# A change to a kernel

A Trainium2 kernel in raw Bass. Each change is traced through the code before it is run; then its result is given, and at the end why.

## The inputs

From the reference program:

~~~python
D_MODEL = 1024
BATCH = 1
SEQ = 256
DEPTH = 2
CONV_CH = D_MODEL // 2
CONV_WIDTH = 31
SB_HEADS = 8
SB_HEAD_DIM = 64
SB_WIDTH = SB_HEADS * SB_HEAD_DIM
Q_BLOCK = 128
EV_IN = 2 * CONV_CH + 3 * SB_WIDTH
EV_OUT_IN = CONV_CH + SB_WIDTH
LRU_WIDTH = D_MODEL
LRU_BLOCKS = 8
LRU_BLOCK_SIZE = LRU_WIDTH // LRU_BLOCKS
LRU_CONV_WIDTH = 4
LRU_C = 8.0
N_GROUPS = 4
EXPERTS_PER_GROUP = 4
N_EXPERTS = N_GROUPS * EXPERTS_PER_GROUP
TOP_K = 2
GROUP_SCORE_K = 2
D_FF_EXPERT = 512
MOE_BLOCK = 128
N_EVEN = (DEPTH + 1) // 2
N_ODD = DEPTH // 2
EPS = 1e-6
GRID_W = 64
CTX_LEN = 256
HEAD_DIM = 64
BLOCK = 128
WINDOW = 128
A_HEADS = 4
A_KV_HEADS = 2
B_HEADS = 4
B_KV_HEADS = 2
C_HEADS = 8
C_Q_RANK = 256
C_KV_RANK = 128
C_NOPE_DIM = 64
C_ROPE_DIM = 32
C_V_DIM = 64
D_MIX = (A_HEADS + B_HEADS) * HEAD_DIM + C_HEADS * C_V_DIM
D_FF = 4 * D_MODEL
ROPE_THETA = 10000.0
NORM_EPS = 1e-6
NEG_INF = -1e30
DEEPNORM_ALPHA = (2 * DEPTH) ** 0.25
DEEPNORM_BETA = (8 * DEPTH) ** -0.25
def setup_inputs(seed=0):
    out = dict(first_inputs(seed))
    for name, value in second_inputs(seed + 1).items():
        if name != "x":
            out[name + "_2"] = value
    return out
def setup_inputs(seed=0):
    import zlib
    import numpy as np
    out = dict(_drawn_inputs(seed))
    spreads = {}
    factors = {'ev_dw_b': 3.266,
     'ev_ln_g': 3.429,
     'ev_ln_b': 5.492,
     'ev_q_g': 2.865,
     'ev_k_g': 4.342,
     'od_conv_b': 2.675,
     'od_rg_b': 8.0,
     'od_ig_b': 4.665,
     'ctx_2': 6.501,
     'c_ctx_2': 2.748,
     'b_mod_2': 7.107,
     'sink_a_2': 64.0,
     'q_norm_b_2': 8.0,
     'k_norm_b_2': 8.0,
     'mla_q_norm_2': 8.0,
     'mla_kv_norm_2': 8.0,
     'w_uq_2': 5.377,
     'w_uk_2': 5.838}
    for name, (base, spread) in spreads.items():
        noise = np.random.default_rng([zlib.crc32(name.encode()), seed]).standard_normal(out[name].shape)
        drawn = base * np.exp(spread * noise) if base else spread * noise
        out[name] = __import__('jax').numpy.asarray(drawn.astype(out[name].dtype))
    for name, factor in factors.items():
        out[name] = (out[name] * factor).astype(out[name].dtype)
    return out
~~~

## The kernel

This version passes the check below. Parts that the changes do not touch are left out, as marked.

~~~python
import math
from contextlib import ExitStack
import numpy as np
import concourse.bass as bass
from concourse import mybir
# ... lines 6 to 44 stand in the diff
    ("evq", 1), ("evk", 1), ("odw", 32), ("odb", 8), ("rgb", 8), ("igb", 8), ("lam", 8),
# ... lines 46 to 49 left out
POFF = {}
_o = 0
for _n, _w in PARAMS:
    POFF[_n] = (_o, _w)
# ... lines 54 to 60 stand in the diff
for _n, _w in CONSTS:
    COFF[_n] = (_o, _w)
    _o += _w
NCON = _o
def constants():
    c = np.zeros((P, NCON), np.float32)
    def put(name, a):
        o, w = COFF[name]
        c[:a.shape[0], o:o + a.shape[1]] = a
    i, j = np.arange(P)[:, None], np.arange(P)[None, :]
    put("ident", (i == j).astype(np.float32))
    put("ones", np.ones((P, P), np.float32))
    put("blk64", (i // 64 == j // 64).astype(np.float32))
# ... lines 74 to 79 stand in the diff
    for m in range(P):
# ... lines 81 to 108 left out
class Tok:
    def __init__(self, sem, val):
        self.sem, self.val = sem, val
class Queue:
    def __init__(self, sem):
        self.sem, self.n, self.q, self.last, self.pending = sem, 0, [], None, []
    def __call__(self, fn, *after, sig=True):
        self.q.append((self.pending + list(after), fn, sig))
        self.pending = []
        if sig:
            self.n += 1
# ... lines 120 to 126 stand in the diff
                    continue
                if isinstance(t, (list, tuple)):
                    wait(t)
# ... lines 130 to 140 stand in the diff
class Turn:
    def __init__(self, slots):
        self.slots, self.i = slots, -1
    def take(self):
        self.i = (self.i + 1) % len(self.slots)
        return self.slots[self.i]
def build(nc, d):
    F32 = mybir.dt.float32
    ALU = mybir.AluOpType
# ... lines 150 to 156 stand in the diff
        ring = sb("ring", NSLOT * CW)
        XXt = sb("XX", 8 * 512)
# ... lines 159 to 165 stand in the diff
        WORK = 20480
        work = sb("work", WORK)
        bank = [ctx.enter_context(nc.psum_tensor(f"bank{i}", [P, 512], F32)) for i in range(8)]
        slot_sem = [ctx.enter_context(nc.semaphore(f"s_slot{i}")) for i in range(NSLOT)]
        s_in = ctx.enter_context(nc.semaphore("s_in"))
        s_out = ctx.enter_context(nc.semaphore("s_out"))
        T = Queue(ctx.enter_context(nc.semaphore("s_pe")))
        V = Queue(ctx.enter_context(nc.semaphore("s_dve")))
        A = Queue(ctx.enter_context(nc.semaphore("s_act")))
        G = Queue(ctx.enter_context(nc.semaphore("s_pool")))
        XX = XXt[:, :].rearrange("p (k n) -> p k n", k=8)
        HH = HHt[:, :].rearrange("p (k n) -> p k n", k=8)
        def par_(name, i=0, n=1, rows=slice(0, P)):
            o, w = POFF[name]
            return par[rows, o + i:o + i + n]
        def con_(name, rows=slice(0, P), a=0, b=None):
            o, w = COFF[name]
            return con[rows, o + a:o + (w if b is None else b)]
        def tt(E, out, a, b, op, *after):
            return E(lambda e: e.tensor_tensor(out, a, b, op), *after)
        def ts(E, out, a, s1, s2, op0, op1, *after):
            if s2 is None:
                return E(lambda e: e.tensor_scalar(out, a, s1, None, op0), *after)
            return E(lambda e: e.tensor_scalar(out, a, s1, s2, op0, op1), *after)
        def stt(out, a, s, b, op0, op1, *after):
            return V(lambda e: e.scalar_tensor_tensor(out=out, in0=a, scalar=s, in1=b, op0=op0, op1=op1), *after)
        def cp(E, out, a, *after):
            return E(lambda e: e.tensor_copy(out, a), *after)
        def act(out, a, f, *after, scale=1.0, bias=0.0, accum=None):
            if accum is None:
                return A(lambda e: e.activation(out, a, f, bias=bias, scale=scale), *after)
            return A(lambda e: e.activation(out, a, f, bias=bias, scale=scale, accum_out=accum), *after)
        def mm(out, l, r, start, stop, *after, sig=False, skip=False):
            return T(lambda e: e.matmul(out, l, r, start=start, stop=stop, skip_group_check=skip), *after, sig=sig)
        def mms(out, pairs, *after):
            for i, (l, r) in enumerate(pairs):
                t = mm(out, l, r, i == 0, i == len(pairs) - 1, *(after if i == 0 else ()), sig=i == len(pairs) - 1)
            return t
        def tp(out, a, *after, sig=False):
            n = a.shape[0]
            return T(lambda e: e.transpose(out, a, con_("ident", slice(0, n), 0, n)), *after, sig=sig)
# ... lines 207 to 213 left out
        def bc(ap, n):
            return ap.unsqueeze(1).broadcast_to([ap.shape[0], n, ap.shape[1]])
        class Chunk:
            def __init__(self, i):
                self.slot, self.released = i % NSLOT, None
                self.ready = Tok(slot_sem[self.slot], 16 * (i // NSLOT + 1))
# ... lines 220 to 254 stand in the diff
        MW = 2560
        def rms_mod(x, gname, mod, s0, t_mod, t_x):
# ... lines 257 to 268 left out
        H1 = HH[:, :, 0:256]
        O1 = HH[:, :, 256:512]
        def moe(l, mod, t_h):
            w = [MW]
            def wk(n):
                w[0] += n
                return work[:, w[0] - n:w[0]]
            bR = bank[0]
# ... lines 277 to 283 stand in the diff
            ge = lambda ap: ap.rearrange("p (g e f) -> p g e f", e=4, f=4)
            lt = con_("lt").rearrange("p (e f) -> p e f", e=4)
# ... lines 286 to 295 left out
            t_s = act(sc, bR[:, 0:32], ACT.Sigmoid, t)
            t_b = tt(V, bi.rearrange("p (a e) -> p a e", a=2), sc.rearrange("p (a e) -> p a e", a=2), bc(par_("rb", 0, 16), 2), ADD, t_s)
            t_t = rank_below(g4(top), g4(bi), 8, 2, t_b)
# ... lines 299 to 369 stand in the diff
                return work[:, w[0] - n:w[0]]
            up = wk(4 * 286).rearrange("p (c n) -> p c n", c=4)
            cv = wk(1024).rearrange("p (c n) -> p c n", c=4)
            qT = wk(1024).rearrange("p (c n) -> p c n", c=4)
            kT = wk(1024).rearrange("p (c n) -> p c n", c=4)
# ... lines 375 to 381 stand in the diff
                ck = chunk("evin", j)
                b = bs.take()
                for m in range(2):
# ... lines 385 to 390 stand in the diff
                b = bs.take()
# ... lines 392 to 398 left out
                tu = tt(V, up[:, 2 * j:2 * j + 2, 30:286], sg[:, 2 * j:2 * j + 2, :],
# ... lines 400 to 405 stand in the diff
            sq = [sqw[:, 0:2, :], sqw[:, 2:4, :]]
            rs = [sqw[:, 4:6, :], sqw[:, 6:8, :]]
            use = [[], []]
            for n, (dst, gain) in enumerate(((qT, gq), (kT, par_("evk")))):
                for j in range(2):
# ... lines 411 to 420 left out
                    t2 = mms(b2.t[:, :], [(con_("blk64"), sq[i].rearrange("p m n -> p (m n)"))], ta, b2.free)
# ... lines 422 to 424 left out
                    tv = stt(dst[:, 2 * j:2 * j + 2, :], pv, gain, sq[i], MUL, MUL, tv, t_gq)
# ... lines 426 to 431 stand in the diff
                b = bs.take()
# ... lines 433 to 435 left out
                ck.released = t
# ... lines 437 to 453 stand in the diff
            ob = Turn([Slot(bank[i]) for i in (5, 6)])
# ... lines 455 to 461 left out
            S_, B_ = {}, {}
            o_end = [None]
            pair = {}
            for i in range(10):
                if i < 8:
# ... lines 467 to 475 left out
                    a.free = z.free = [tv]
# ... lines 477 to 483 stand in the diff
                    s, ts_ = S_[h]
# ... lines 485 to 497 left out
                if i >= 2:
# ... lines 499 to 507 left out
                    if h % 2 == 1:
# ... lines 509 to 519 stand in the diff
            t2 = mms(b[:, 256:512], [(con_("ones"), sq4[:, k, :]) for k in range(4)], tq)
            t2 = act(rstd, b[:, 256:512], ACT.Sqrt, t2, scale=1.0 / 512, bias=EPS)
            t2 = vrecip(mu, rstd, t2)
            t2 = tt(V, cv, cv, bc(mu, 4), MUL, t2)
            t_o = []
# ... lines 525 to 533 stand in the diff
                for m in range(2):
                    t = mms(b.t[:, 256 * m:256 * m + 256], [(ck.view(8)[:, k, P * m:P * m + P], src[:, k, :]) for k in range(8)],
                            ck.ready, b.free, t_src)
                ck.released = t
                for m in range(2):
                    o_ = 2 * j + m
# ... lines 540 to 547 stand in the diff
                return work[:, w[0] - n:w[0]]
# ... lines 549 to 568 left out
            t = ts(V, sm(9), lam, 0.0, 8.0, MIN, MUL, t)
# ... lines 570 to 576 stand in the diff
                b = bs.take()
# ... lines 578 to 586 left out
                else:
                    ta = act(xp[:, c:c + 2, 3:259], pv, ACT.Copy, t)
                    for m in range(2):
                        n = c + m
                        tv = ts(V, xc[:, n, :], xp[:, n, 0:256], par_("odw", 4 * n), par_("odb", n), MUL, ADD, ta, t0)
                        for q in range(1, 4):
# ... lines 593 to 598 stand in the diff
            for n in range(8):
# ... lines 600 to 602 left out
                t_r.append(act(rr[:, n, :], b.t[:, 0:256], ACT.Sigmoid, t, bias=par_("rgb", n)))
# ... lines 604 to 609 stand in the diff
                ta = act(th[:, n, :], rr[:, n, :], ACT.Tanh, t_r[n], t_ls, scale=ls8[:, n:n + 1])
# ... lines 611 to 621 left out
        def mix2(l, mod, t_mod, t_x):
            last = l == 1
            w = [0]
            def wk(n):
                w[0] += n
                return work[:, w[0] - n:w[0]]
# ... lines 628 to 741 left out
            R = slice(64, 96)
# ... lines 743 to 813 left out
            SM, PT = {}, {}
# ... lines 815 to 922 left out
        def gated(dst, src, mod, j, n, ends, t, tmp_slot):
# ... lines 924 to 928 left out
            tv = stt(dst[:, 0:n], dst[:, 0:n], ALPHA, s.t[:, 0:n], MUL, ADD, ta)
# ... lines 930 to 939 stand in the diff
            tmp = Turn([Slot(work[:, 512 * i:512 * i + 512]) for i in range(2)])
            ends = []
            for j in range(4):
# ... lines 943 to 947 left out
                ck.released = t
            join()
            t_x = ln_res(n, None, "l1g", "l1b", l, ends)
            s1 = m1t[:, 16:32].rearrange("p (k n) -> p k n", n=2)
            t = ts(V, s1, mod[:, 32:40, :], 1.0, None, ADD, None)
            t_h = []
            for k in range(8):
                for q in range(n // 256):
                    c = slice(256 * q, 256 * q + 256)
                    t_h.append(ts(V, HH[:, k, c], XX[:, k, c], s1[:, k, q:q + 1], mod[:, 24 + k, q:q + 1], MUL, ADD, t, t_x[k]))
            join()
            F = work[:, 0:8192].rearrange("p (f n) -> p f n", f=16)
# ... lines 960 to 966 stand in the diff
                for j in range(8):
                    ck = chunk("fc1", l, 8 * f + j)
                    for m in range(2):
# ... lines 970 to 974 left out
                        tv = tt(V, F[:, 2 * j + m, 0:n], s.t[:, 0:n], s.t[:, 0:n], MUL, ta, t_f2)
# ... lines 976 to 981 stand in the diff
                    b = bs.take()
# ... lines 983 to 988 left out
                    else:
                        s = tmp.take()
                        tv = tt(V, s.t[:, 0:n], b.t[:, 0:n], Yc[:, o_, 0:n], ADD, t, t_yc[o_], s.free)
# ... lines 992 to 1025 stand in the diff
            for dst, src in loads:
                sp.dma_start(dst, src).then_inc(s_in, 16)
            for i, ck in enumerate(chunks):
                if i >= NSLOT:
                    r = chunks[i - NSLOT].released
                    sp.wait_ge(r.sem, r.val)
                sp.dma_start(ck.t, d["ws"][i]).then_inc(slot_sem[ck.slot], 16)
            for t in t_x:
                sp.wait_ge(t.sem, t.val)
# ... lines 1035 to 1040 left out
        def _(dve):
            V.emit(dve)
        @block.scalar
        def _(a):
            A.emit(a)
# ... lines 1046 to 1052 stand in the diff
        return a.T
# ... lines 1054 to 1056 left out
    X = {k: f(v) for k, v in x.items()}
    def one(key):
# ... lines 1059 to 1088 left out
        if n == "fc1":
            return tiles(X["w_fc1_2"][key[1]], 256 * key[2], 256 * key[2] + 256)
# ... lines 1091 to 1097 stand in the diff
        if key[0] == "win" and key[2] == 5:
# ... lines 1099 to 1102 left out
    par = np.zeros((P, NPAR), np.float32)
    def put(name, a):
        o, w = POFF[name]
        par[:, o:o + w] = a
# ... lines 1107 to 1137 left out
    xT = np.ascontiguousarray(X["x"][0].T.reshape(8, P, 256).transpose(1, 0, 2))
    cT = np.ascontiguousarray(X["ctx_2"][0].T.reshape(8, P, 256).transpose(1, 0, 2))
    return {"ws": ws, "par": par, "con": constants(), "xT": xT, "cT": cT}
def kernel(**inputs):
    import concourse.bacc as _bacc
# ... lines 1143 to 1154 stand in the diff
~~~

## The check

Each version is built for the chip and then run in the instruction-level simulator with its race detector on. The run must end, and the outputs must be finite and agree with the reference within bounds. A version can fail by a data race, a semaphore race, a deadlock, NaN or inf, wrong values, a read of memory that it has not written, or a refusal by the build. The simulator fills memory that was never written with NaN and refuses most reads of bytes that still belong to an earlier tile.

## Change 1, to the kernel above

~~~diff
--- before.py
+++ after.py
@@ -6,39 +6,10 @@
 P = 128
 CW = 2048
 NSLOT = 10
+NCHUNK = 24 * 4 + 14 + 13 + 2 * 96 + 2 * 44
+CAP = 64
 EPS = 1e-6
 ALPHA = 4.0 ** 0.25
-def weight_plan():
-    plan = []
-    def mod(l):
-        plan.extend(("mod", l, k, g) for k in range(8) for g in range(3))
-    def mod2(l):
-        plan.extend(("mod2", l, k, g) for k in range(8) for g in range(3))
-    def moe(l):
-        for e in range(17):
-            if e < 16:
-                for j in range(2):
-                    plan.extend((("w1", l, e, j), ("w3", l, e, j)))
-            if e > 0:
-                plan.extend(("w2", l, e - 1, j) for j in range(2))
-    mod(0)
-    plan.extend(("evin", j) for j in range(10))
-    plan.extend(("evout", j) for j in range(4))
-    moe(0)
-    mod(1)
-    plan.extend(("odin", j) for j in range(8))
-    plan.append(("rgig",))
-    plan.extend(("odout", j) for j in range(4))
-    moe(1)
-    for l in range(2):
-        mod2(l)
-        plan.extend(("win", l, j) for j in range(6))
-        plan.extend((("uq", l), ("ukv", l)))
-        plan.extend(("wout", l, j) for j in range(4))
-        for f in range(2):
-            plan.extend(("fc1", l, 8 * f + j) for j in range(8))
-            plan.extend(("fc2", l, f, d) for d in range(8))
-    return plan
 PARAMS = [
     ("c", 8), ("c2", 8), ("cc2", 8), ("mod_b0", 48), ("mod_b1", 48), ("b_mod0", 48), ("b_mod1", 48),
     ("mixg0", 8), ("mixg1", 8), ("ffng0", 8), ("ffng1", 8), ("dww", 124), ("dwb", 4), ("lng", 4), ("lnb", 4),
@@ -54,7 +25,7 @@
     _o += _w
 NPAR = _o
 CONSTS = [("ident", 128), ("ones", 128), ("blk64", 128), ("ntri", 128), ("nones", 128), ("strict", 128),
-          ("win0", 128), ("win1", 128), ("rot64", 128), ("rot32", 128), ("lt", 16),
+          ("iota", 256), ("win0", 128), ("win1", 128), ("rot64", 128), ("rot32", 128), ("lt", 16),
           ("cos64", 256), ("sin64", 256), ("cos32", 256), ("sin32", 256)]
 COFF = {}
 _o = 0
@@ -74,6 +45,7 @@
     put("ntri", -(i >= j).astype(np.float32))
     put("nones", -np.ones((P, P), np.float32))
     put("strict", (i < j).astype(np.float32))
+    put("iota", np.broadcast_to(np.arange(1, 257, dtype=np.float32), (P, 256)))
     put("win0", np.where(j <= i, 0.0, -1e30).astype(np.float32))
     put("win1", np.where(j >= i, 0.0, -1e30).astype(np.float32))
     r = np.zeros((P, P), np.float32)
@@ -120,7 +92,9 @@
             self.last = Tok(self.sem, self.n)
             return self.last
     def emit(self, eng):
-        seen = {}
+        self.regs = None
+        self.run(eng, self.q, {})
+    def run(self, eng, items, seen):
         def wait(after):
             for t in after:
                 if t is None:
@@ -130,11 +104,30 @@
                 elif seen.get(t.sem.name, 0) < t.val:
                     eng.wait_ge(t.sem, t.val)
                     seen[t.sem.name] = t.val
-        for after, fn, sig in self.q:
-            wait(after)
-            ins = fn(eng)
-            if sig:
-                ins.then_inc(self.sem, 1)
+        for item in items:
+            if isinstance(item, Load):
+                wait([item.after])
+                if self.regs is None:
+                    self.regs = [eng.alloc_register(f"n{i}_{self.sem.name}") for i in range(16)]
+                for i in range(0, 16, 4):
+                    eng.reg_load(self.regs[i:i + 4], item.ap[0:1, i:i + 4])
+            elif isinstance(item, Above):
+                with eng.If_lt(self.regs[item.reg], item.limit + 1):
+                    eng.drain().then_inc(self.sem, item.n)
+                with eng.Else():
+                    self.run(eng, item.items, dict(seen))
+            else:
+                after, fn, sig = item
+                wait(after)
+                ins = fn(eng)
+                if sig:
+                    ins.then_inc(self.sem, 1)
+class Load:
+    def __init__(self, ap, after):
+        self.ap, self.after = ap, after
+class Above:
+    def __init__(self, reg, limit, items, n):
+        self.reg, self.limit, self.items, self.n = reg, limit, items, n
 class Slot:
     def __init__(self, t):
         self.t, self.free = t, []
@@ -150,7 +143,7 @@
     ACT = mybir.ActivationFunctionType
     AX = mybir.AxisListType
     MUL, ADD, MAX, MIN, SUB = ALU.mult, ALU.add, ALU.max, ALU.min, ALU.subtract
-    plan = weight_plan()
+    plan = []
     with ExitStack() as ctx:
         def sb(name, n):
             return ctx.enter_context(nc.sbuf_tensor(name, [P, n], F32))
@@ -159,7 +152,8 @@
         HHt = sb("HH", 8 * 512)
         par = sb("par", NPAR)
         con = sb("con", NCON)
-        modt = sb("modt", 96)
+        modt = [sb(f"modt{i}", 96) for i in range(2)]
+        cnt = ctx.enter_context(nc.sbuf_tensor("cnt", [P, 16], mybir.dt.int32))
         m1t = sb("m1t", 32)
         condt = sb("condt", 24)
         small = sb("small", 256)
@@ -220,35 +214,70 @@
                 self.t = ring[:, self.slot * CW:(self.slot + 1) * CW]
             def view(self, k):
                 return self.t.rearrange("p (k n) -> p k n", k=k)
-        chunks = [Chunk(i) for i in range(len(plan))]
-        at = [0]
+        chunks = []
         def chunk(*key):
-            assert plan[at[0]] == key, (plan[at[0]], key)
-            at[0] += 1
-            return chunks[at[0] - 1]
+            plan.append(key)
+            chunks.append(Chunk(len(chunks)))
+            return chunks[-1]
+        def above(reg, limit, body, slots):
+            frees = [list(s.free) for s in slots]
+            qs = (T, V, A)
+            held = [(q.q, q.n) for q in qs]
+            assert not any(q.pending for q in qs)
+            for q in qs:
+                q.q = []
+            body()
+            for q, (items, n) in zip(qs, held):
+                if q.n > n:
+                    items.append(Above(reg, limit, q.q, q.n - n))
+                    q.last = Tok(q.sem, q.n)
+                q.q = items
+            for s, f in zip(slots, frees):
+                s.free = f + list(s.free)
         banks = Turn([Slot(b) for b in bank])
-        def modulation(which, l, cond, n, bias, after):
-            b = bank[0]
-            out = b[:, 0:48 * n].rearrange("p (j n) -> p j n", n=n)
-            for k in range(8):
+        acc = [Slot(work[:, WORK - 4096 + 2048 * i:WORK - 2048 + 2048 * i]) for i in range(2)]
+        class Modulation:
+            def __init__(self, which, l, conds, parts, bias, out):
+                n = len(conds)
+                self.mod = modt[out][:, 0:48 * n].rearrange("p (j n) -> p j n", n=n)
+                self.ends = []
+                self.gen = self.parts(which, l, conds, parts, bias)
+            def step(self, n=1):
+                for _ in range(n):
+                    next(self.gen, None)
+            def end(self):
+                for _ in self.gen:
+                    pass
+                return self.mod, self.ends
+            def parts(self, which, l, conds, parts, bias):
+                b = bank[7]
                 for g in range(3):
-                    ck = chunk(which, l, k, g)
-                    for j in range(16):
-                        t = mm(out[:, 16 * g + j, :], ck.t[:, j * P:(j + 1) * P], cond[:, k, :], k == 0 and g == 0 and j == 0,
-                               k == 7, ck.ready if j == 0 else None, after if k + g + j == 0 else None,
-                               sig=j == 15, skip=True)
-                    ck.released = t
-            mod = modt[:, 0:48 * n].rearrange("p (j n) -> p j n", n=n)
-            o, w = POFF[bias]
-            bb = par[:, o:o + 48].unsqueeze(2).broadcast_to([P, 48, n])
-            return mod, tt(V, mod, out, bb, ADD, t)
+                    on = [i for i in range(len(conds)) if g < parts[i]]
+                    for k in range(8):
+                        ck = chunk(which, l, k, g)
+                        for i in on:
+                            a, c = acc[i], conds[i][:, k:k + 1]
+                            if k == 0:
+                                t = ts(V, a.t, ck.t, c, None, MUL, None, ck.ready, a.free, t_c)
+                            else:
+                                t = stt(a.t, ck.t, c, a.t, MUL, ADD, ck.ready, a.end)
+                            a.end = t
+                        ck.released = t
+                        yield
+                    for i in on:
+                        for j in range(16):
+                            t = mm(b[:, 16 * i + j:16 * i + j + 1], acc[i].t[:, P * j:P * j + P], con_("ones", b=1), True, True,
+                                   acc[i].end, list(self.ends), t_in, sig=j == 15)
+                        acc[i].free = [t]
+                        self.ends.append(tt(V, self.mod[:, 16 * g:16 * g + 16, i], b[:, 16 * i:16 * i + 16],
+                                            par_(bias, 16 * g, 16), ADD, t))
+                    yield
         loads = [(par[:, :], d["par"]), (con[:, :], d["con"]), (XX[:, :, 0:256], d["xT"]), (XX[:, :, 256:512], d["cT"])]
         t_in = Tok(s_in, 16 * len(loads))
-        cnd = condt[:, :].rearrange("p (a k) -> p a k", a=3)
         o = POFF["c"][0]
         t_c = act(condt[:, :], par[:, o:o + 24], ACT.Silu, t_in)
-        cond1 = condt[:, 0:8].unsqueeze(2)
-        cond2 = condt[:, 8:24].rearrange("p (a k) -> p k a", a=2)
+        cond1 = [condt[:, 0:8]]
+        cond2 = [condt[:, 8:16], condt[:, 16:24]]
         sqw = work[:, 0:2048].rearrange("p (k n) -> p k n", k=8)
         rst = work[:, 2048:2304]
         std = work[:, 2304:2560]
@@ -277,7 +306,7 @@
             rw = par_("rw", 0, 128).rearrange("p (k e) -> p k e", k=8)
             for t2 in range(2):
                 t = mms(bR[:, 16 * t2:16 * t2 + 16], [(H1[:, k, P * t2:P * t2 + P], rw[:, k, :]) for k in range(8)], t_h)
-            sc, bi, top, sel, gate = wk(32), wk(32), wk(32), wk(32), wk(32)
+            sc, bi, top, sel, gate, mask, pq = [wk(32) for _ in range(7)]
             c1, c2 = wk(128), wk(128)
             gs, gsel, den, rden = wk(8), wk(8), wk(2), wk(2)
             g4 = lambda ap: ap.rearrange("p (g e) -> p g e", e=4)
@@ -299,71 +328,211 @@
             t = tt(V, sel, bi, top, MUL, t_t)
             t = V(lambda e: e.tensor_reduce(gs, g4(sel), AX.X, ADD), t)
             t_g = rank_below(g4(gsel), g4(gs), 2, 1, t)
-            t = tt(V, g4(sel), g4(top), gsel.unsqueeze(2).broadcast_to([P, 8, 4]), MUL, t_g)
-            t = tt(V, sel, sel, sc, MUL, t)
+            t_m = tt(V, g4(mask), g4(top), gsel.unsqueeze(2).broadcast_to([P, 8, 4]), MUL, t_g)
+            t = tt(V, sel, mask, sc, MUL, t_m)
             t = V(lambda e: e.tensor_reduce(den, sel.rearrange("p (a e) -> p a e", a=2), AX.X, ADD), t)
             t = vrecip(rden, den, t)
             t = tt(V, gate.rearrange("p (a e) -> p a e", a=2), sel.rearrange("p (a e) -> p a e", a=2),
                    rden.unsqueeze(2).broadcast_to([P, 2, 16]), MUL, t)
-            bG = bank[1]
-            for t2 in range(2):
-                tg = tp(bG[0:16, P * t2:P * t2 + P], gate[:, 16 * t2:16 * t2 + 16], t, sig=t2 == 1)
-            gT = wk(256)
-            tg = act(gT[0:16, :], bG[0:16, 0:256], ACT.Copy, tg)
+            t_gate = t
+            bP = bank[1]
+            mm(bP[:, 0:16], con_("strict"), mask[:, 0:16], True, True, t_m)
+            mms(bP[:, 16:32], [(con_("strict"), mask[:, 16:32]), (con_("ones"), mask[:, 0:16])])
+            t = mms(bP[:, 32:48], [(con_("ones"), mask[:, 0:16]), (con_("ones"), mask[:, 16:32])])
+            t_pq = stt(pq, bP[:, 0:32], 1.0, mask, ADD, MUL, t)
+            t_n = cp(V, cnt[0:1, :], bP[0:1, 32:48], t)
+            for q in (T, V, A):
+                q.q.append(Load(cnt, t_n))
+            Pm = wk(2048).rearrange("p (a e c) -> p a e c", a=2, c=CAP)
+            Pg = wk(2048).rearrange("p (a e c) -> p a e c", a=2, c=CAP)
+            f3 = lambda ap: ap.rearrange("p a e c -> p (a e) c")
+            t_P = tt(V, f3(Pm), bc(con_("iota", b=CAP), 32), pq.unsqueeze(2).broadcast_to([P, 32, CAP]), ALU.is_equal, t_pq)
+            t_Pg = tt(V, f3(Pg), f3(Pm), gate.unsqueeze(2).broadcast_to([P, 32, CAP]), MUL, t_P, t_gate)
+            rows = work[:, 0:2048].rearrange("p (a n) -> p a n", a=2)
             Y = [bank[4 + i // 2][:, 256 * (i % 2):256 * (i % 2) + 256] for i in range(8)]
-            hb = Turn([Slot(bank[i]) for i in range(3)])
-            gb = Turn([Slot(wk(256)) for _ in range(2)])
-            actb = Turn([Slot(wk(1024).rearrange("p (m n) -> p m n", m=4)) for _ in range(2)])
+            bs = Turn([Slot(bank[i]) for i in range(4)])
+            for s in bs.slots:
+                s.free = [t_s, t_pq, t_n]
+            t_rows = []
+            for a in range(2):
+                for h in range(2):
+                    b = bs.take()
+                    for k in range(4):
+                        t = tp(b.t[:, P * k:P * k + P], H1[:, 4 * h + k, P * a:P * a + P], b.free, t_h, sig=k == 3)
+                    o_ = rows[:, a, 512 * h:512 * h + 512]
+                    t_rows.append(act(o_, b.t[:, :], ACT.Copy, t) if h else cp(V, o_, b.t[:, :], t))
+                    b.free = [t_rows[-1]]
+            t_z = [V(lambda e, i=i: e.memset(bank[4 + i][:, :], 0.0)) for i in range(4)]
+            xg = [Slot(wk(1024).rearrange("p (k c) -> p k c", k=8)) for _ in range(2)]
+            ygT = [Slot(wk(1024).rearrange("p (k c) -> p k c", k=8)) for _ in range(2)]
+            yg = [Slot(wk(1024)) for _ in range(2)]
+            PT = [Slot(wk(256)) for _ in range(2)]
+            ab = [Slot(wk(256).rearrange("p (m c) -> p m c", m=4)) for _ in range(2)]
             sl = Turn([Slot(wk(256)) for _ in range(2)])
-            sl2 = Turn([Slot(wk(256)) for _ in range(2)])
-            bank3 = Slot(bank[3])
-            for s in hb.slots:
-                s.free = [t_s, tg]
-            done = {}
-            t_y = None
-            for e in range(17):
-                if e < 16:
-                    g_, ab = gb.take(), actb.take()
-                    t = mm(bank3.t[:, 0:256], con_("ident", slice(0, 16), e, e + 1).broadcast_to([16, P]), gT[0:16, :],
-                           True, True, tg, bank3.free, sig=True)
-                    t_gb = act(g_.t, bank3.t[:, 0:256], ACT.Copy, t, g_.free)
-                    bank3.free = [t_gb]
-                    ends = []
-                    for j in range(2):
-                        c1_, c3_ = chunk("w1", l, e, j), chunk("w3", l, e, j)
-                        v1, v3 = c1_.view(8), c3_.view(8)
+            Px = Slot(wk(128).rearrange("p (a c) -> p a c", a=2))
+            xx = Slot(wk(512).rearrange("p (k c) -> p k c", k=8))
+            xs = Slot(wk(256))
+            xa = [[Slot(wk(256).rearrange("p (m c) -> p m c", m=4)) for _ in range(3)] for _ in range(2)]
+            xT_ = Slot(wk(512).rearrange("p (k c) -> p k c", k=8))
+            xy = Slot(wk(1024))
+            xP = Slot(wk(256))
+            wts, tok = {}, {}
+            def gather(p):
+                x = xg[p % 2]
+                tok["xg", p] = []
+                for h in range(2):
+                    b = bs.take()
+                    for k in range(4):
+                        o_ = 4 * h + k
+                        t = mms(b.t[:, P * k:P * k + P],
+                                [(rows[:, a, P * o_:P * o_ + P], Pm[:, a, 2 * p:2 * p + 2, :].rearrange("p e c -> p (e c)")) for a in range(2)],
+                                b.free, t_rows, t_P)
+                    o_ = x.t[:, 4 * h:4 * h + 4, :]
+                    pv = b.t[:, :].rearrange("p (k c) -> p k c", k=4)
+                    te = act(o_, pv, ACT.Copy, t, x.free) if h else cp(V, o_, pv, t, x.free)
+                    b.free = [te]
+                    tok["xg", p].append(te)
+            def spread(p):
+                b = bs.take()
+                for a in range(2):
+                    t = tp(b.t[:, P * a:P * a + P], Pg[:, a, 2 * p:2 * p + 2, :].rearrange("p e c -> p (e c)"), b.free, t_Pg, sig=a == 1)
+                te = act(PT[p % 2].t, b.t[:, 0:256], ACT.Copy, t, PT[p % 2].free)
+                b.free = [te]
+                tok["PT", p] = te
+            def up(v1, v3, x, tx, ready):
+                b = bs.take()
+                for j in range(2):
+                    for n, v in enumerate((v1[j], v3[j])):
                         for m in range(2):
-                            b = hb.take()
-                            t1 = mms(b.t[:, 0:256], [(v1[:, k, P * m:P * m + P], H1[:, k, :]) for k in range(8)],
-                                     c1_.ready, b.free)
-                            t3 = mms(b.t[:, 256:512], [(v3[:, k, P * m:P * m + P], H1[:, k, :]) for k in range(8)], c3_.ready)
-                            s, s2 = sl.take(), sl2.take()
-                            ts_ = act(s.t, b.t[:, 0:256], ACT.Silu, t3, s.free)
-                            tv = tt(V, s2.t, s.t, b.t[:, 256:512], MUL, ts_, s2.free)
-                            s.free = b.free = [tv]
-                            tv = tt(V, ab.t[:, 2 * j + m, :], s2.t, g_.t, MUL, tv, t_gb, ab.free)
-                            s2.free = [tv]
-                            ends.append(tv)
-                        c1_.released, c3_.released = t1, t3
-                    g_.free = [ends[-1]]
-                    done[e] = (ab, ends)
-                if e > 0:
-                    ab, ends = done[e - 1]
-                    for j in range(2):
-                        ck = chunk("w2", l, e - 1, j)
-                        v2 = ck.view(4)
-                        for m in range(4):
-                            o_ = 4 * j + m
-                            for f in range(4):
-                                t_y = mm(Y[o_], v2[:, f, P * m:P * m + P], ab.t[:, f, :], e == 1 and f == 0 and o_ % 2 == 0,
-                                         e == 16 and f == 3, ck.ready, ends[f], sig=f == 3 and m == 3, skip=True)
-                        ck.released = t_y
-                    ab.free = [t_y]
+                            o_ = 256 * n + CAP * (2 * j + m)
+                            t = mms(b.t[:, o_:o_ + CAP], [(v[:, k, P * m:P * m + P], x[:, k, :]) for k in range(8)],
+                                    ready[j][n], b.free, tx)
+                return b, t
+            def swiglu(b, t, s, dst):
+                te = act(s.t, b.t[:, 0:256], ACT.Silu, t, s.free)
+                te = tt(V, dst.t, s.t.rearrange("p (m c) -> p m c", m=4), b.t[:, 256:512].rearrange("p (m c) -> p m c", m=4),
+                        MUL, te, dst.free)
+                s.free = b.free = [te]
+                return te
+            def down(v2, x, tx, ready):
+                b = bs.take()
+                for o_ in range(8):
+                    t = mms(b.t[:, CAP * o_:CAP * o_ + CAP],
+                            [(v2[o_ // 4][:, f, P * (o_ % 4):P * (o_ % 4) + P], x[:, f, :]) for f in range(4)],
+                            ready[o_ // 4], b.free, tx)
+                return b, t
+            def more(e, body):
+                def second():
+                    body(1)
+                    above(e, 2 * CAP, lambda: (body(2), body(3)), bs.slots)
+                above(e, CAP, second, bs.slots)
+            def pick(e, r, gated):
+                for a in range(2):
+                    i = 16 * a + e
+                    io = con_("iota", a=CAP * r, b=CAP * r + CAP)
+                    if gated:
+                        t = ts(V, Px.t[:, a, :], io, pq[:, i:i + 1], gate[:, i:i + 1], ALU.is_equal, MUL, Px.free)
+                    else:
+                        t = ts(V, Px.t[:, a, :], io, pq[:, i:i + 1], None, ALU.is_equal, None, Px.free)
+                return t
+            def h_part(e):
+                x = xg[(e // 2) % 2]
+                c = slice(CAP * (e % 2), CAP * (e % 2) + CAP)
+                cks = [chunk(n, l, e, j) for j in range(2) for n in ("w1", "w3")]
+                v1, v3 = [cks[0].view(8), cks[2].view(8)], [cks[1].view(8), cks[3].view(8)]
+                b, t = up(v1, v3, x.t[:, :, c], tok["xg", e // 2], [[cks[0].ready, cks[1].ready], [cks[2].ready, cks[3].ready]])
+                x.free = [t]
+                tok["a", e] = swiglu(b, t, sl.take(), ab[e % 2])
+                def body(r):
+                    tp_ = pick(e, r, False)
+                    b = bs.take()
+                    for k in range(8):
+                        t = mms(b.t[:, CAP * k:CAP * k + CAP], [(rows[:, a, P * k:P * k + P], Px.t[:, a, :]) for a in range(2)], b.free, tp_)
+                    Px.free = [t]
+                    te = act(xx.t, b.t[:, :].rearrange("p (k c) -> p k c", k=8), ACT.Copy, t, xx.free)
+                    b.free = [te]
+                    b, t = up(v1, v3, xx.t, te, [[None, None]] * 2)
+                    xx.free = [t]
+                    tok["x", e, r] = swiglu(b, t, xs, xa[e % 2][r - 1])
+                more(e, body)
+                for ck in cks:
+                    ck.released = Tok(T.sem, T.n)
+            def w2_part(e):
+                cks = [chunk("w2", l, e, j) for j in range(2)]
+                v2 = [ck.view(4) for ck in cks]
+                b, t = down(v2, ab[e % 2].t, tok["a", e], [ck.ready for ck in cks])
+                ab[e % 2].free = [t]
+                y = ygT[(e // 2) % 2]
+                c = slice(CAP * (e % 2), CAP * (e % 2) + CAP)
+                te = cp(V, y.t[:, :, c], b.t[:, :].rearrange("p (k c) -> p k c", k=8), t, y.free)
+                b.free = [te]
+                tok["y", e] = te
+                def body(r):
+                    t = pick(e, r, True)
+                    b = bs.take()
+                    for a in range(2):
+                        t = tp(b.t[0:CAP, P * a:P * a + P], Px.t[:, a, :], b.free, t, sig=a == 1)
+                    Px.free = [t]
+                    tP = act(xP.t[0:CAP, :], b.t[0:CAP, 0:256], ACT.Copy, t, xP.free)
+                    b.free = [tP]
+                    b, t = down(v2, xa[e % 2][r - 1].t, tok["x", e, r], [None, None])
+                    xa[e % 2][r - 1].free = [t]
+                    te = cp(V, xT_.t, b.t[:, :].rearrange("p (k c) -> p k c", k=8), t, xT_.free)
+                    b.free = [te]
+                    ty = []
+                    for h in range(2):
+                        b = bs.take()
+                        for k in range(4):
+                            t = tp(b.t[0:CAP, P * k:P * k + P], xT_.t[:, 4 * h + k, :], te, b.free, sig=k == 3)
+                        ty.append(cp(V, xy.t[0:CAP, 512 * h:512 * h + 512], b.t[0:CAP, :], t, xy.free))
+                        b.free = [ty[-1]]
+                    xT_.free = [t]
+                    for o_ in range(8):
+                        t = mm(Y[o_], xy.t[0:CAP, P * o_:P * o_ + P], xP.t[0:CAP, :], False, False, tP, ty, t_z, sig=o_ == 7, skip=True)
+                    xy.free = xP.free = [t]
+                more(e, body)
+                for ck in cks:
+                    ck.released = Tok(T.sem, T.n)
+            def turn(p):
+                y = ygT[p % 2]
+                tok["yg", p] = []
+                for h in range(2):
+                    b = bs.take()
+                    for k in range(4):
+                        t = tp(b.t[:, P * k:P * k + P], y.t[:, 4 * h + k, :], tok["y", 2 * p], tok["y", 2 * p + 1], b.free, sig=k == 3)
+                    o_ = yg[p % 2].t[:, 512 * h:512 * h + 512]
+                    te = act(o_, b.t[:, :], ACT.Copy, t, yg[p % 2].free) if h else cp(V, o_, b.t[:, :], t, yg[p % 2].free)
+                    b.free = [te]
+                    tok["yg", p].append(te)
+                y.free = [t]
+            def scatter(p):
+                for o_ in range(8):
+                    t = mm(Y[o_], yg[p % 2].t[:, P * o_:P * o_ + P], PT[p % 2].t, False, p == 7, tok["yg", p], tok["PT", p], t_z,
+                           sig=o_ == 7, skip=True)
+                yg[p % 2].free = PT[p % 2].free = [t]
+                return t
+            gather(0)
+            spread(0)
+            for p in range(9):
+                if p < 8:
+                    h_part(2 * p)
+                if p > 0:
+                    turn(p - 1)
+                if p < 8:
+                    h_part(2 * p + 1)
+                    w2_part(2 * p)
+                if p > 0:
+                    t_y = scatter(p - 1)
+                if p < 7:
+                    gather(p + 1)
+                    spread(p + 1)
+                if p < 8:
+                    w2_part(2 * p + 1)
             ends = []
             for o_ in range(8):
                 ends.append(stt(X1[:, o_, :], Y[o_], mod[:, 40 + o_, 0:1], X1[:, o_, :], MUL, ADD, t_y))
             return ends
-        def even(mod, t_h):
+        def even(mod, t_h, bg):
             w = [MW]
             def wk(n):
                 w[0] += n
@@ -375,7 +544,7 @@
             vt = wk(1024).rearrange("p (c n) -> p c n", c=2)
             sg = wk(1024).rearrange("p (c n) -> p c n", c=4)
             t0 = V(lambda e: e.memset(up[:, :, 0:30], 0.0))
-            bs = Turn([Slot(b) for b in bank])
+            bs = Turn([Slot(b) for b in bank[0:7]])
             val = []
             t_u = []
             for j in range(2):
@@ -385,6 +554,7 @@
                     t = mms(b.t[:, 256 * m:256 * m + 256], [(ck.view(8)[:, k, P * m:P * m + P], H1[:, k, :]) for k in range(8)],
                             ck.ready, b.free, t_h)
                 ck.released = t
+                bg.step()
                 val.append((b, t))
             for j in range(2):
                 ck = chunk("evin", 2 + j)
@@ -400,6 +570,16 @@
                         vb.t[:, :].rearrange("p (m n) -> p m n", m=2), MUL, ta, tv)
                 vb.free = [tu]
                 t_u.append(tu)
+                bg.step()
+            t_cv = [None] * 4
+            def taps(c, a, z):
+                for j in range(a, z):
+                    xin = up[:, c, j:j + 256]
+                    wj = par_("dww", 31 * c + j)
+                    if j == 0:
+                        t_cv[c] = ts(V, cv[:, c, :], xin, wj, par_("dwb", c), MUL, ADD, t_u[c // 2], t0)
+                    else:
+                        t_cv[c] = stt(cv[:, c, :], xin, wj, cv[:, c, :], MUL, ADD, t_cv[c])
             gq = small[:, 0:1]
             t_gq = ts(V, gq, par_("evq"), 0.125, None, MUL, None, t_in)
             t_qk = {}
@@ -426,6 +606,9 @@
                     b.free = [tv]
                     use[i] = [tv]
                     t_qk[n, j] = tv
+                    bg.step()
+                    for c in range(4):
+                        taps(c, 4 * (2 * n + j), 4 * (2 * n + j) + 4)
             t_v = []
             for j in range(2):
                 ck = chunk("evin", 8 + j)
@@ -437,17 +620,9 @@
                 ta = act(vt[:, :, 256 * j:256 * j + 256], b.t[:, :].rearrange("p (m n) -> p m n", m=2), ACT.Copy, t)
                 b.free = [ta]
                 t_v.append(ta)
-            t_cv = [None] * 4
-            def taps(c, a, z):
-                for j in range(a, z):
-                    xin = up[:, c, j:j + 256]
-                    wj = par_("dww", 31 * c + j)
-                    if j == 0:
-                        t_cv[c] = ts(V, cv[:, c, :], xin, wj, par_("dwb", c), MUL, ADD, t_u[c // 2], t0)
-                    else:
-                        t_cv[c] = stt(cv[:, c, :], xin, wj, cv[:, c, :], MUL, ADD, t_cv[c])
-            for b in bs.slots:
-                pass
+                bg.step()
+                for c in range(4):
+                    taps(c, 16 + 4 * j, 20 + 4 * j)
             free = [f for s in bs.slots for f in s.free]
             zb = Turn([Slot(bank[i]) for i in range(3)])
             bb = Turn([Slot(bank[i]) for i in (3, 4)])
@@ -477,7 +652,8 @@
                     tv = tt(V, two(s.t), two(s.t), bc(st, 2), MUL, tv)
                     S_[i] = (s, tv)
                     for c in range(4):
-                        taps(c, 4 * i, min(31, 4 * i + 4))
+                        taps(c, 24 + i, min(31, 25 + i))
+                    bg.step()
                 if 1 <= i <= 8:
                     h = i - 1
                     c, r = h // 2, slice(64 * (h % 2), 64 * (h % 2) + 64)
@@ -509,11 +685,11 @@
                         ta = act(O1[:, 4 + c, :], o.t[:, 0:256], ACT.Copy, t)
                         o.free = [ta]
                         o_end[0] = ta
-            b = bank[7]
+            b = bank[4]
             sq4 = sqw[:, 0:4, :]
             mu, rstd = rst, std
             t_all = list(t_cv)
-            t = mms(b[:, 0:256], [(con_("ones"), cv[:, k, :]) for k in range(4)], t_all, free)
+            t = mms(b[:, 0:256], [(con_("ones"), cv[:, k, :]) for k in range(4)], t_all, bb.slots[1].free)
             t = ts(V, mu, b[:, 0:256], 1.0 / 512, None, MUL, None, t)
             t = tt(V, cv, cv, bc(mu, 4), SUB, t)
             tq = act(sq4, cv, ACT.Square, t)
@@ -525,9 +701,9 @@
             for c in range(4):
                 t_o.append(act(O1[:, c, :], cv[:, c, :], ACT.Silu, t2, scale=par_("lng", c), bias=par_("lnb", c)))
             return t_o + [o_end[0]]
-        def project_out(name, src, mod, t_src, bl):
+        def project_out(name, src, mod, t_src, bg):
             ends = []
-            bs = Turn([Slot(b) for b in bl])
+            bs = Turn([Slot(b) for b in bank[0:7]])
             for j in range(4):
                 ck = chunk(name, j)
                 b = bs.take()
@@ -540,8 +716,9 @@
                     tv = stt(X1[:, o_, :], b.t[:, 256 * m:256 * m + 256], mod[:, 16 + o_, 0:1], X1[:, o_, :], MUL, ADD, t)
                     ends.append(tv)
                 b.free = [tv]
+                bg.step()
             return ends
-        def odd(mod, t_h):
+        def odd(mod, t_h, bg):
             w = [MW]
             def wk(n):
                 w[0] += n
@@ -570,7 +747,7 @@
             t_ls = tt(V, sm(10), sm(8), sm(9), ADD, t)
             ls8 = sm(10)
             t0 = V(lambda e: e.memset(xp[:, :, 0:3], 0.0))
-            bs = Turn([Slot(b) for b in bank])
+            bs = Turn([Slot(b) for b in bank[0:7]])
             t_x, t_y = {}, []
             for j in range(8):
                 ck = chunk("odin", j)
@@ -593,6 +770,7 @@
                             tv = stt(xc[:, n, :], xp[:, n, q:q + 256], par_("odw", 4 * n + q), xc[:, n, :], MUL, ADD, tv)
                         t_x[n] = tv
                 b.free = [ta]
+                bg.step()
             ck = chunk("rgig")
             vw = ck.view(16)
             t_r, t_i = [], []
@@ -604,6 +782,7 @@
                 t_i.append(act(ii[:, n, :], b.t[:, 256:512], ACT.Sigmoid, t, bias=par_("igb", n)))
                 b.free = [t_i[-1]]
             ck.released = t
+            bg.step(4)
             t_ix = tt(V, ii, ii, xc, MUL, t_i, [t_x[n] for n in range(8)])
             t_a = []
             for n in range(8):
@@ -930,10 +1109,9 @@
             s.free = [tv]
             ends.append(tv)
             return ta
-        def layer2(l, t_x):
+        def layer2(l, t_x, mod, t_mod, bg):
             last = l == 1
             n = 256 if last else 512
-            mod, t_mod = modulation("mod2", l, cond2, 2, f"b_mod{l}", [t_c])
             t_o = mix2(l, mod, t_mod, t_x)
             join()
             bs = Turn([Slot(b) for b in bank])
@@ -960,7 +1138,7 @@
             Yc = work[:, 8192:12288].rearrange("p (f n) -> p f n", f=8)
             rl = Turn([Slot(work[:, 12288 + 512 * i:12800 + 512 * i]) for i in range(2)])
             tmp = Turn([Slot(work[:, 13312 + 512 * i:13824 + 512 * i]) for i in range(2)])
-            bs = Turn([Slot(b) for b in bank])
+            bs = Turn([Slot(b) for b in bank[0:7]])
             ends, t_f2, t_yc = [], None, {}
             for f in range(2):
                 t_f = []
@@ -976,6 +1154,7 @@
                         s.free = [tv]
                         t_f.append(tv)
                     ck.released = t
+                    bg.step()
                 for o_ in range(8):
                     ck = chunk("fc2", l, f, o_)
                     v = ck.view(16)
@@ -992,34 +1171,41 @@
                         b.free = [tv]
                         gated(XX[:, o_, :], s.t, mod, 40 + o_, n, ends, tv, Turn([Slot(Yc[:, o_, :])]))
                         s.free = [ends[-1]]
+                    bg.step()
                 t_f2 = t
             join()
             t_x = ln_res(n, None, "l2g", "l2b", l, ends)
             join()
             return t_x
-        mod, t_mod = modulation("mod", 0, cond1, 1, "mod_b0", [t_c])
+        mod, t_mod = Modulation("mod", 0, cond1, [3], "mod_b0", 0).end()
         t_h = rms_mod(X1, "mixg0", mod, 0, t_mod, t_in)
         join()
-        t_o = even(mod, t_h)
+        bg = Modulation("mod", 1, cond1, [3], "mod_b1", 1)
+        t_o = even(mod, t_h, bg)
         join()
-        t_x = project_out("evout", O1, mod, t_o, bank)
+        t_x = project_out("evout", O1, mod, t_o, bg)
+        mod1, t_mod1 = bg.end()
         t_h = rms_mod(X1, "ffng0", mod, 24, t_mod, t_x)
         join()
         t_x = moe(0, mod, t_h)
         join()
-        mod, t_mod = modulation("mod", 1, cond1, 1, "mod_b1", [t_c])
+        mod, t_mod = mod1, t_mod1
         t_h = rms_mod(X1, "mixg1", mod, 0, t_mod, t_x)
         join()
-        t_o = odd(mod, t_h)
+        bg = Modulation("mod2", 0, cond2, [3, 3], "b_mod0", 0)
+        t_o = odd(mod, t_h, bg)
         join()
-        t_x = project_out("odout", O1, mod, t_o, bank)
+        t_x = project_out("odout", O1, mod, t_o, bg)
+        mod1, t_mod1 = bg.end()
         t_h = rms_mod(X1, "ffng1", mod, 24, t_mod, t_x)
         join()
         t_x = moe(1, mod, t_h)
         join()
-        t_x = layer2(0, t_x)
-        t_x = layer2(1, t_x)
-        assert at[0] == len(plan)
+        bg = Modulation("mod2", 1, cond2, [3, 1], "b_mod1", 1)
+        t_x = layer2(0, t_x, mod1, t_mod1, bg)
+        mod, t_mod = bg.end()
+        t_x = layer2(1, t_x, mod, t_mod, bg)
+        assert len(plan) == NCHUNK
         block = ctx.enter_context(nc.Block())
         @block.sync
         def _(sp):
@@ -1046,7 +1232,8 @@
         @block.gpsimd
         def _(pool):
             G.emit(pool)
-def lay_out(x):
+    return plan
+def lay_out(x, plan):
     f = lambda a: np.asarray(a)
     def cols(a):
         a = f(a).reshape(-1, P)
@@ -1091,7 +1278,6 @@
         if n == "fc2":
             _, l, h, o = key
             return tiles(X["w_fc2_2"][l][2048 * h:2048 * h + 2048], P * o, P * o + P)
-    plan = weight_plan()
     ws = np.zeros((len(plan), P, CW), np.float32)
     for i, key in enumerate(plan):
         a = one(key)
@@ -1143,12 +1329,12 @@
     from concourse import mybir as _mybir
     from concourse.bass_utils import run_bass_kernel_spmd as _run
     nc = _bacc.Bacc("TRN2", target_bir_lowering=False, num_devices=1)
-    arrays, d = {}, {}
-    for name, a in lay_out(inputs).items():
-        arrays[f"in_{name}_dram"] = a
-        d[name] = nc.dram_tensor(f"in_{name}_dram", a.shape, _mybir.dt.from_np(a.dtype), kind="ExternalInput").ap()
-    d["out"] = nc.dram_tensor("out_0_dram", (P, 8, 256), _mybir.dt.float32, kind="ExternalOutput").ap()
-    build(nc, d)
+    shapes = {"ws": (NCHUNK, P, CW), "par": (P, NPAR), "con": (P, NCON), "xT": (P, 8, 256), "cT": (P, 8, 256)}
+    f32 = _mybir.dt.float32
+    d = {n: nc.dram_tensor(f"in_{n}_dram", s, f32, kind="ExternalInput").ap() for n, s in shapes.items()}
+    d["out"] = nc.dram_tensor("out_0_dram", (P, 8, 256), f32, kind="ExternalOutput").ap()
+    plan = build(nc, d)
+    arrays = {f"in_{n}_dram": a for n, a in lay_out(inputs, plan).items()}
     r = _run(nc, [arrays], core_ids=[0])
     o = r.results[0]["out_0_dram"]
     return np.ascontiguousarray(o.transpose(1, 0, 2).reshape(1024, 256).T).reshape(1, 256, 1024)
~~~

### Trace

1. The diff, in order.
 - Header: `weight_plan` goes; `NCHUNK` and `CAP = 64` come in; `con` gains `iota`, 256 columns.
 - `emit`/`run`, `Load`, `Above`: 16 registers per engine, a branch, and a drain that increments by `item.n`.
 - Buffers: `modt` becomes two tensors of 96; `cnt` is int32 [P,16].
 - `chunk` appends to `plan`; `above` holds the T, V and A queues aside.
 - `Modulation`: V accumulates in `acc` (work 16384:20480), PE sums into bank 7.
 - `moe`: routed gather and scatter, banks 0-3 rotating, banks 4-7 as `Y`.
 - `even`, `odd`, `project_out`, `layer2`: `bg.step()`, seven banks, and in `even` bank 4 in place of bank 7.
 - Drivers: `bg` objects, with parts `[3]`, `[3]`, `[3, 3]`, `[3, 1]`; shapes are declared beforehand.

2. Chunk count. The modulations take 4 x 24 = 96. With `[3, 1]`, condition 0 still consumes all three g, so it is 24 as well. `evin` 10 + `evout` 4 = 14; `odin` 8 + `rgig` 1 + `odout` 4 = 13; each MoE has 16 x (4 + 2) = 96; each layer 2 has 6 + 2 + 4 + 32 = 44. `NCHUNK` agrees.

3. SBUF, in floats per partition. ring 20480, XX and HH 8192, con 2576, work 20480, modt 192, cnt 16, m1t 32, condt 24, small 256: 52248, or 208992 bytes. The usable amount on trn2 is about 208 KiB, according to the Trainium skill's SBUF page. That leaves about 1000 floats for `par`. The printed entries give 450; part of the list is left out, and `rw` (128) and `rb` (16) are visible in use. The sum cannot be completed, but nothing printed passes the limit.

4. MoE work space. It starts at 2560. Small tiles take 224 + 256 + 20 = 500; Pm and Pg 4096; xg, ygT and yg 6144; PT, ab and sl 1536; Px 128, xx 512, xs 256, xa 1536, xT_ 512, xy 1024, xP 256. The total is 16500, ending at 19060, below 20480. `acc` overlaps it, but every `bg` started before a `moe` is ended before it, and a `join()` stands between. `odd`'s and `even`'s full extents are left out, so their distance from 16384 cannot be formed.

5. Can the branch leave a semaphore short? A skipped block runs `eng.drain().then_inc(self.sem, item.n)` with `item.n = q.n - n`. The other arm runs the same items, a nested `Above` counted in it. Both arms end at the same value. The Trainium skill's PSUM page says drain waits for the engine to go fully idle, so an increment there does not overtake earlier work. `seen` is copied into the arm, so waits met only there are not assumed later. All three engines load the same `cnt` after `t_n`, so they branch alike. Closed.

6. Routing values. `pq = (rank + 1) * mask`, and ranks match `iota` 1..256. Round 0 covers 1..64; `more` adds 65..128 above 64, and 129..192 and 193..256 above 128. All counts up to 256 are covered. Counts are written by V from bank 1 into int32, and the small integers survive.

7. Does `Y` accumulate without a first flag? `t_z` memsets banks 4-7 to 0.0, and every `Y` matmul has start False. The PSUM page accepts this on trn2: adding to zero and overwriting agree. Scatter and extra matmuls wait `t_z`; V reads after `t_y`, the last PE instruction of `scatter(7)`, which comes after `w2_part(15)`. Closed.

8. Banks 0-3. First trip: free is `[t_s, t_pq, t_n]`, covering the readers of banks 0 and 1. Middle trip: `up` writes, ACT reads the first half, V the second after `te`, and `b.free = [te]`. Across a branch, `s.free = f + list(s.free)` keeps both sets. In `ab`, expert e+2 waits `ab.free`, set by `w2_part(e)`, which is issued before `h_part(e+2)`. Last trip: p = 8 runs only `turn(7)` and `scatter(7)`. Closed.

9. Bank 7 in `Modulation`. With two conditions, can PE write columns 16:32 while V reads 0:16? The matmuls wait `list(self.ends)`, which already holds condition 0's addition, so no. The next part waits the whole list again. `acc` is rewritten only after `a.free`, the PE token. In `even`, the layer-norm sums move to bank 4 and wait `bb.slots[1].free`, which is that bank's slot.

10. Which bytes of `modt` does each Modulation write? `on = [i for i in range(len(conds)) if g < parts[i]]`. For `[3, 1]`, condition 1 is present only at g = 0, so `self.mod[:, 16 * g:16 * g + 16, i]` writes `mod[:, 0:16, 1]` and never `mod[:, 16:48, 1]`. The view is `p (j n)` with n = 2, so entry (j, 1) is column 2j + 1; for j = 32..39 that is the odd columns 65..79 of `modt[1]`.

11. Does anything else write those columns? Output 1 is also used by `Modulation("mod", 1, cond1, [3], "mod_b1", 1)`, where n = 1: its view is columns 0:48. Outputs 0 are a different tensor, `modt[0]`. `modt` is named only inside `Modulation`, among the printed lines. So columns 65..79, odd, are never written.

12. Is there a reader? `layer2(1, ...)` executes, unchanged, `s1 = m1t[:, 16:32]...` and `t = ts(V, s1, mod[:, 32:40, :], 1.0, None, ADD, None)`. The operand is [P, 8, 2], both conditions, with no test of `last`. It reads columns 64..79 of `modt[1]`, eight of them unwritten. In the earlier kernel a single `modt` and both conditions for all 48 rows supplied these bytes. In `layer2(0)` the parts are `[3, 3]`, so all were written there.

13. Does the result reach the output? With `n = 256`, `for q in range(n // 256)` takes only q = 0, so `s1[:, k, 1]` is not used in the following lines. The output would stay finite and right. The read itself is nevertheless of memory filled with NaN, and the check lists a read of unwritten memory as a failure. It lies on every schedule, as the instruction is unconditional.

14. Weighing. The branch protocol, the zeroed accumulation, the chunk plan and bank 7 close. The remaining fault is the second-condition column of `mod[:, 32:40, :]` in the last layer, certain on each run. It is expected to stop the run as a read of unwritten bytes by the VectorE addition; the alternative is that the unused NaN goes unnoticed.

Verdict before the run: it reads memory that it has not written, or goes out of bounds (chance of passing: 23 in 100).

### Result

The version read memory that it had not written, or went out of bounds.

~~~text
RuntimeError: Attempt to read data for sbuf tensor modt1 (id: 12) accessed memory that's partially uninitialized
~~~

## Trying a fix

Step 12 found this fault. The message's tensor `modt1` is `modt[1]`, and "partially uninitialized" fits `mod[:, 32:40, :]`: condition 0 is written, condition 1 is not under `[3, 1]`. The read must take only the `n // 256` conditions used; no other printed line reads unwritten columns.

~~~diff
--- before.py
+++ after.py
@@ -1128,5 +1128,5 @@
             t_x = ln_res(n, None, "l1g", "l1b", l, ends)
             s1 = m1t[:, 16:32].rearrange("p (k n) -> p k n", n=2)
-            t = ts(V, s1, mod[:, 32:40, :], 1.0, None, ADD, None)
+            t = ts(V, s1[:, :, 0:n // 256], mod[:, 32:40, 0:n // 256], 1.0, None, ADD, None)
             t_h = []
             for k in range(8):
~~~

With `n = 256` the addition reads only condition 0 of `modt[1]`, which all three parts write; with `n = 512` it is unchanged. The loop over `q` uses exactly the columns of `s1` that are now written. No token, count or space changes. The remaining risk is a left-out line of `mix2` or `gated` that reads condition 1 of the last layer's rows 16 to 47, or a later fault that this stop hid. Chance of passing: 85 in 100.

The patched version passed the check.

The patched version passed: the narrowed addition reads only what its loop uses, and the read is gone, so the fault is cured with no order added and the routed MoE and `[3, 1]` kept. It was not run on a chip. "The read must take only" is too strong: parts `[3, 3]` would also write the columns, at the price of that saving. That no other line reads them rested partly on the left-out bodies of `gated` and `mix2`.

## Why change 1 failed

The deciding rule is that a VectorE instruction may not read unwritten memory, even where the result is dropped; it comes from the stated check. Before change 1 the same addition stood in the kernel, but `modulation` wrote all 48 rows for both conditions into the single `modt`. Only the checker objects: in the last layer no printed line uses `s1[:, k, 1]`, so on a chip (not run) the stale value would go unused, as far as the printed lines show.

The trace in hindsight. The verdict before the run was right. Steps 10 to 12 decided it and hold. The recount agrees with them, as it does with the 52248 floats of step 3 and the end at 19060 of step 4. The result settles the doubt in step 14 whether "the unused NaN goes unnoticed": the checker stopped at the read. Steps 3, 4 and 11 met left-out lines (the rest of `par`, the extents in `odd` and `even`, other uses of `modt`) and said so; the patched version, which differs from the failing one only in the narrowed addition, shows no failure there in the simulator.

To carry over. When a change stops producing part of a tensor because its result is no longer needed, check each unchanged read whose range takes in that part, including those whose surplus columns are computed and then ignored.
